# A change to a kernel

A Trainium2 kernel in raw Bass. Each change is traced through the code before it is run; then its result is given, and at the end why.

## The inputs

From the reference program:

~~~python
D_MODEL = 1024
BATCH = 1
SEQ = 256
DEPTH = 1
HEAD_DIM = 64
SB_HEADS = 8
MB_HEADS = 8
SB_WIDTH = SB_HEADS * HEAD_DIM
MB_WIDTH = MB_HEADS * HEAD_DIM
SB_QBLOCK = 128
MB_BLOCK = 256
MB_TOPK = 3
MB_QCHUNK = 64
REL_BUCKETS = 32
REL_MAX_DIST = 128
IN_WIDTH = 3 * SB_WIDTH + 3 * MB_WIDTH + 2 * D_MODEL
N_EXPERTS = 64
N_GROUPS = 8
TOPK_GROUPS = 4
TOPK_EXPERTS = 8
EXPERT_FF = 256
SHARED_FF = 256
ROUTED_SCALE = 2.5
MOE_ROW_BLOCK = 256
N_MOD = 6
EPS = 1e-6
NEG = -1e30
GRID_W = 64
NEG_INF = -1e30
NA_HEADS = 8
NA_HEAD_DIM = 64
NA_WIN_H = 8
NA_WIN_W = 16
NA_QBLOCK_W = 16
NA_BAND_W = NA_QBLOCK_W + NA_WIN_W
NA_WIDTH = NA_HEADS * NA_HEAD_DIM
MLA_HEADS = 8
MLA_QK_NOPE = 64
MLA_QK_ROPE = 32
MLA_V_DIM = 64
MLA_Q_LORA = 256
MLA_KV_LORA = 128
MLA_QBLOCK = 128
MLA_WIDTH = MLA_HEADS * MLA_V_DIM
ROPE_THETA = 10000.0
MIX_WIDTH = NA_WIDTH + MLA_WIDTH
D_IN = 3 * NA_WIDTH + MLA_Q_LORA + MLA_KV_LORA + MLA_QK_ROPE
D_FF = 2816
_drawn_inputs = setup_inputs
def setup_inputs(seed=0):
    out = dict(first_inputs(seed))
    for name, value in second_inputs(seed + 1).items():
        if name != "x":
            out[name + "_2"] = value
    return out
def setup_inputs(seed=0):
    import zlib
    import numpy as np
    out = dict(_drawn_inputs(seed))
    spreads = {}
    factors = {'mla_q_norm_g_2': 2.843, 'ffn2_post_g_2': 3.271}
    for name, (base, spread) in spreads.items():
        noise = np.random.default_rng([zlib.crc32(name.encode()), seed]).standard_normal(out[name].shape)
        drawn = base * np.exp(spread * noise) if base else spread * noise
        out[name] = __import__('jax').numpy.asarray(drawn.astype(out[name].dtype))
    for name, factor in factors.items():
        out[name] = (out[name] * factor).astype(out[name].dtype)
    return out
~~~

## The kernel

This version passes the check below. Parts that the changes do not touch are left out, as marked.

~~~python
import math
from contextlib import ExitStack
import concourse.bass as bass
import numpy as np
from concourse import mybir
ALU = mybir.AluOpType
ACT = mybir.ActivationFunctionType
F32 = mybir.dt.float32
F32R = mybir.dt.float32r
BF16 = mybir.dt.bfloat16
AX = mybir.AxisListType.X
P = 128
T = 256
TB = T // P
D = 1024
DC = D // P
HD = 64
# ... lines 18 to 23 left out
BIG = 1e30
# ... lines 25 to 41 left out
CAP = 96
C_ID, C_TRI, C_MASK, C_MIN, C_NA, C_COS, C_SIN, C_IOTA, C_END = 0, 128, 256, 384, 512, 576, 608, 640, 768
# ... lines 44 to 47 left out
def build(nc, a, out):
    ctx = ExitStack()
    with ctx:
# ... lines 51 to 60 left out
        xt_hi = sb("xt_hi", [P, DC, T], F32R)
        xt_lo = sb("xt_lo", [P, DC, T], F32R)
# ... lines 63 to 71 left out
        con = sb("con", [P, C_END])
        ones = sb("ones", [P, P])
# ... lines 74 to 94 left out
        shift1, gain1 = area(0, D), area(4, D)
        v_tok = area(0, TB * D).rearrange("p (b n) -> p b n", b=TB)
# ... lines 97 to 99 left out
        qT, kT = ([area(24 + 4 * i, 4 * T).rearrange("p (m t) -> p m t", m=4) for i in (0, 2)],
# ... lines 101 to 116 left out
        na_bias = [area(0, NH * T).rearrange("p (h k) -> p h k", h=NH),
                   att[:, 1024:3072].rearrange("p (h k) -> p h k", h=NH)]
        v2 = area(8, TB * 512).rearrange("p (b n) -> p b n", b=TB)
        small = area(18, TB * SMALL).rearrange("p (b n) -> p b n", b=TB)
        qT2 = area(28, 4 * T).rearrange("p (m t) -> p m t", m=4)
        kT2 = area(32, 4 * T).rearrange("p (m t) -> p m t", m=4)
        q_tok = area(36, TB * QW).rearrange("p (b n) -> p b n", b=TB)
        kv_tok = area(42, TB * KVW).rearrange("p (b n) -> p b n", b=TB)
        k_full = area(28, TB * QW).rearrange("p (b n) -> p b n", b=TB)
# ... lines 126 to 131 stand in the diff
        s_buf = [att[:, i * 2 * T:(i + 1) * 2 * T].rearrange("p (h k) -> p h k", h=2) for i in range(2)]
        def pT_sb(k, n):
            return (area(24, 4 * T) if k else att[:, 1024:2048])[:, (n % 2) * 2 * T:(n % 2 + 1) * 2 * T]
        def pair_heads(hp):
            return 4 * (hp // 2) + hp % 2, 4 * (hp // 2) + hp % 2 + 2
        def of_pair(t, hp):
            first = pair_heads(hp)[0]
            return t.rearrange("p (h d) -> p h d", h=NH)[:, first:first + 3:2, :]
        o_mb = att[:, 2048:3072].rearrange("p (b n) -> p b n", b=TB)
# ... lines 141 to 146 left out
        def bank(i):
            return ps[i // 2][:, i % 2, :]
        ident = con[:, C_ID:C_ID + P]
        tri = con[:, C_TRI:C_TRI + P]
        t_dram = nc.dram_tensor("t_scratch", (P, NH, BX), F32, kind="Internal").ap()
        n_dram = nc.dram_tensor("n_scratch", (64, NH, NR), F32, kind="Internal").ap()
        class Stream:
            def __init__(self, tag):
# ... lines 155 to 160 left out
                self.xt_ps, self.xt_hi, self.xt_lo = sem(tag + "xt_ps"), sem(tag + "xt_hi"), sem(tag + "xt_lo")
        M, OV = Stream("m_"), Stream("o_")
        h_ready, x_ready = sem("h_ready"), sem("x_ready")
        in_ = {n: sem("in_" + n) for n in ("c", "x", "con", "bada", "g1", "g2", "relb", "bucket", "rpb",
                                           "tb", "nb", "tw", "nw", "wrt", "rbias", "gains", "post",
                                           "outg", "ff2g")}
        chain_v, chain_a, chain_p = sem("chain_v"), sem("chain_a"), sem("chain_p")
# ... lines 168 to 173 left out
        sb_z, sb_zc, sb_ab, sb_ln, sb_r = sem("sb_z"), sem("sb_zc"), sem("sb_ab"), sem("sb_ln"), sem("sb_r")
        sb_i, sb_t, sb_a, sb_o, sb_oh, sb_ol = (sem("sb_i"), sem("sb_t"), sem("sb_a"), sem("sb_o"),
                                                sem("sb_oh"), sem("sb_ol"))
        s_ps, s_max, s_exp, s_pt, s_ptc, s_o, s_fin = (sem("s_ps"), sem("s_max"), sem("s_exp"),
                                                       sem("s_pt"), sem("s_ptc"), sem("s_o"), sem("s_fin"))
# ... lines 179 to 196 left out
        def dense_w(buf, u, c4, lo, n):
            return buf[:, u, c4 * 512 + lo:c4 * 512 + lo + n]
# ... lines 199 to 207 left out
        tok = [t[:, :, :].rearrange("p c t -> p (c t)").rearrange("p (b c n) -> p b c n", b=TB, c=DC)
               for t in (xt_hi, xt_lo)]
# ... lines 210 to 230 left out
        def _(sp):
# ... lines 232 to 236 left out
            def load_dense(g, src, width=512, chunks=DC):
                half = chunks // 2
                for u in range(2):
                    free_g(g, u=u if dense_before(g) else 1)
                    dst = raw_dense(g, u)[:, 0:half * width].rearrange("p (c n) -> p c n", c=half)
                    sp.dma_start(dst, src[:, u * half:(u + 1) * half, :]).then_inc(M.landed_g[g % 2][u], 16)
# ... lines 243 to 279 left out
            sp.wait_ge(h_ready, 4)
            sp.dma_start(w_rt, a["w_router"][0].rearrange("(p c) n -> p c n", c=DC)).then_inc(in_["wrt"], 16)
            sp.dma_start(rbias, a["router_bias"].to_broadcast([P, E])).then_inc(in_["rbias"], 16)
# ... lines 283 to 300 left out
            for dst, n in ((final_g, "final_g"), (pre1, "ffn1_pre_g_2"), (post1, "ffn1_post_g_2"),
                           (mixpre, "mix_pre_g_2"), (mixpost, "mix_post_g_2")):
                src = a[n].rearrange("(o n) -> o n", o=1) if n == "final_g" else a[n]
                sp.dma_start(dst, src.to_broadcast([P, D])).then_inc(in_["gains"], 16)
# ... lines 305 to 322 left out
            for i, n in enumerate(("na_out_norm_g_2", "mla_out_norm_g_2")):
                sp.dma_start(outg[:, i * 512:(i + 1) * 512], a[n].to_broadcast([P, 512])).then_inc(in_["outg"], 16)
            sp.dma_start(qn_g, a["mla_q_norm_g_2"].to_broadcast([P, 256])).then_inc(in_["outg"], 16)
            sp.dma_start(kvn_g, a["mla_kv_norm_g_2"].to_broadcast([P, 128])).then_inc(in_["outg"], 16)
# ... lines 327 to 335 left out
            sp.dma_start(pre2, a["ffn2_pre_g_2"].to_broadcast([P, D])).then_inc(in_["ff2g"], 16)
            sp.dma_start(post2, a["ffn2_post_g_2"].to_broadcast([P, D])).then_inc(in_["ff2g"], 16)
# ... lines 338 to 342 left out
        def _(pool):
            pool.memset(ones[:, :], 1.0).then_inc(set_up, 1)
# ... lines 345 to 354 left out
            def link(ins):
                steps[0] += 1
                ins.then_inc(chain_p, 1)
                pool.wait_ge(chain_p, steps[0])
            def roots(k, widths):
# ... lines 360 to 362 left out
                for i in range(kinds):
                    link(pool.tensor_scalar(st[:, 20 + i:20 + n:kinds], st[:, 16 + i:16 + n:kinds], 1.0 / widths[i], EPS,
                                            ALU.mult, ALU.add))
# ... lines 366 to 373 left out
            pool.dma_start(n_dram.rearrange("q h x -> h q x"), rpb_pad.unsqueeze(1).to_broadcast([NH, 64, NR]))\
# ... lines 375 to 379 left out
            for b in range(TB):
                v = na_bias[b].rearrange("p h (r c) -> p (h r) c", r=4)
                m = con[:, C_NA:C_NA + 64].unsqueeze(1).to_broadcast([P, 4 * NH, 64])
                pool.tensor_tensor(v, v, m, ALU.add).then_inc(na_ready, 1)
# ... lines 384 to 389 left out
        def _(act):
            chain = [0]
            def link(ins):
                chain[0] += 1
                ins.then_inc(chain_a, 1)
                act.wait_ge(chain_a, chain[0])
            act.dma_start(c_col, a["c"].rearrange("o (p c) -> p (o c)", c=DC)).then_inc(in_["c"], 16)
            act.dma_start(con[:, :], a["con"]).then_inc(in_["con"], 16)
# ... lines 398 to 401 left out
            act.dma_start(g1_in, a["norm1_g"].to_broadcast([P, D])).then_inc(in_["g1"], 16)
            act.dma_start(g2_in, a["norm2_g"].to_broadcast([P, D])).then_inc(in_["g2"], 16)
            def split_hi(g, u, gated_tile=False, it=None, cols=UNIT, S=M, by=2):
                for half in ((0, 1) if gated_tile and u == 0 else () if gated_tile else (u,)):
                    act.wait_ge(S.landed_g[g % 2][half], at(16 * (g // 2 + 1), it, 8 * by))
                if g:
                    act.wait_ge(S.used_g, at(2 * g + u - 1, it, 2 * by))
                if gated_tile:
                    dst = g_hi[:, u, :].rearrange("p (c g n) -> p c g n", c=4, g=2)
                    act.activation(dst, raw_gated(g, u), ACT.Copy).then_inc(S.hi_g, 1)
                else:
                    act.activation(g_hi[:, u, 0:cols], raw_dense(g, u)[:, 0:cols], ACT.Copy).then_inc(S.hi_g, 1)
            def transposed(k, S=M, base=0):
                for q in range(4):
                    act.wait_ge(S.xt_ps, 4 * k + q + 1)
                    act.activation(quarter(xt_hi, q), quarter_bank(base, q), ACT.Copy).then_inc(S.xt_hi, 1)
            def squares(k, srcs, after, count, scratch):
                for i, src in enumerate(srcs):
                    act.wait_ge(after, count if isinstance(count, int) else count[i])
                    ins = act.activation(scratch(i), src, ACT.Square, accum_out=st[:, 16 + i:17 + i])
                ins.then_inc(ss_a, 1)
            def hi_down(d, it=None, S=M, by=2):
                act.wait_ge(S.landed_d[d % 2], at(16 * (d // 2 + 1), it, 8 * by))
                act.wait_ge(S.used_d, at(d + 1, it, by))
                act.activation(d_hi[:, :], raw_d[:, d % 2, :], ACT.Copy).then_inc(S.hi_d, 1)
            def hi_gated(d, it=None, S=M):
                act.wait_ge(S.tr_done, at(d + 1, it, 2))
                act.activation(at_hi[:, :, :].rearrange("p c t -> p (c t)"), bank(6), ACT.Copy)\
# ... lines 430 to 454 left out
            def sparse_phase():
                def gathered(s, k, it=None):
                    act.wait_ge(ga_ps, at(8 + 4 * s + k + 1, it, 16))
                    pair, c = s // 2 + 1, 4 * (s % 2) + k
                    act.activation(xg_hi[:, pair % 2, c:c + 2, :, :].rearrange("p c e r -> p (c e r)"),
                                   fill_bank(s, k)[:, 0:4 * CAP], ACT.Copy).then_inc(xg_a, 1)
                act.wait_ge(M.used_g, 2 * G_SH + 2)
                for b in range(TB):
                    ins = act.activation(tok[0][:, b, :, :], h_chunks[:, b, :, :], ACT.Copy)
                ins.then_inc(tok_hi, 1)
# ... lines 465 to 469 left out
                def rows_down(s, it=None):
                    for n in range(2):
# ... lines 472 to 475 left out
                        act.activation(y_hi[0:CAP, n * 512:(n + 1) * 512], bank(5 + n)[0:CAP, :], ACT.Copy)\
                            .then_inc(y_a, 1)
                def rows_t(s, it=None):
                    act.wait_ge(M.tr_done, at(D_SP + s + 1, it, 4))
                    act.activation(at_hi[:, :, 0:CAP], bank(5)[:, 0:2 * CAP].rearrange("p (c r) -> p c r", c=2),
                                   ACT.Copy).then_inc(M.at_hi, 1)
                def body(s, it=None):
# ... lines 483 to 488 left out
                    act.activation(pickT[0:CAP, s % 2, :], bank(6)[0:CAP, 0:T], ACT.Copy).then_inc(pt_sb, 1)
# ... lines 490 to 505 left out
            def softmaxes(k, kw):
                def copy_pt(n):
# ... lines 508 to 512 left out
                    act.activation(pT_sb(k, n)[:, 0:w], bank(4 + n % 2)[:, 0:w], ACT.Copy).then_inc(s_ptc, 1)
                for i in range(8):
# ... lines 515 to 519 left out
                    for j in range(2):
                        col = 2 * (n % 4) + j
                        ins = act.activation(s_buf[n % 2][:, j, 0:w], s_buf[n % 2][:, j, 0:w], ACT.Exp,
                                             bias=st[:, 32 + col:33 + col], accum_out=st[:, 40 + col:41 + col])
                    ins.then_inc(s_exp, 1)
# ... lines 525 to 529 left out
            mods = (shift1, gain1, gate1, shift2, gain2, gate2)
            squares(0, [x[:, b, :] for b in range(TB)], in_["x"], 16, lambda i: h[:, i, :])
            def ada_out(t):
                act.wait_ge(M.used_g, 2 * t + 2)
                act.activation(mods[t // 2][:, (t % 2) * 512:(t % 2 + 1) * 512], bank(4 + t % 4), ACT.Copy)\
# ... lines 535 to 544 left out
            def win_out(j):
                act.wait_ge(M.used_g, 2 * (G_WIN + j) + 2)
                b0 = 4 + 2 * (j % 2)
                if j in (0, 1, 3, 4):
                    dst = (qT, kT)[j % 3][j // 3][:, 0:2, :].rearrange("p m t -> p (m t)")
                    act.activation(dst, bank(b0), ACT.Copy, scale=0.125 if j % 3 == 0 else 1.0).then_inc(ev_a, 1)
                elif j in (2, 5):
                    act.wait_ge(h_ready, 2)
                    act.activation(v_tok[:, 0, (j // 3) * 512:(j // 3 + 1) * 512], bank(b0), ACT.Copy)\
                        .then_inc(ev_a, 1)
                else:
                    for b in range(TB):
                        act.activation(sig[:, b, (j - 6) * 512:(j - 5) * 512], bank(b0 + b), ACT.Sigmoid)\
                            .then_inc(ev_a, 1)
            for j in range(N_WIN):
                if j:
                    split_hi(G_WIN + j, 0)
# ... lines 562 to 579 stand in the diff
            def heads_t(k, base, count):
                for q in range(count):
                    act.wait_ge(ot_ps, k + q + 1)
                    act.activation(xt_hi[:, base + 2 * q:base + 2 * q + 2, :].rearrange("p c t -> p (c t)"),
                                   bank(q), ACT.Copy).then_inc(ot_hi, 1)
            heads_t(0, 4, 2)
            split_hi(G_WB + 1, 0)
            split_hi(G_WB + 1, 1)
            split_hi(G_WO, 0)
            split_hi(G_WO, 1)
# ... lines 590 to 593 left out
            act.activation(w_rt_hl[0], w_rt, ACT.Copy).then_inc(rt_whi, 1)
# ... lines 595 to 620 left out
            def win2_out(j):
                act.wait_ge(M.used_g, 2 * (G_WIN2 + j) + 2)
                b0 = 4 + 2 * (j % 2)
                if j < 2:
                    dst = (qT2, kT2)[j][:, 0:2, :].rearrange("p m t -> p (m t)")
                    act.activation(dst, bank(b0), ACT.Copy, scale=0.125 if j == 0 else 1.0).then_inc(ev_a, 1)
                elif j == 2:
                    act.activation(v2[:, 0, :], bank(b0), ACT.Copy).then_inc(ev_a, 1)
                else:
                    act.activation(small[:, 0, :], bank(b0)[:, 0:SMALL], ACT.Copy).then_inc(ev_a, 1)
# ... lines 631 to 637 left out
            srcs = [small[:, b, lo:hi] for b in range(TB) for lo, hi in ((0, 256), (256, 384))]
# ... lines 639 to 643 left out
            for q in range(2):
                act.wait_ge(cn_ps, q + 1)
                w = 512 if q == 0 else 256
                act.activation(xt_hi[:, 2 * q:2 * q + w // T, :].rearrange("p c t -> p (c t)"), bank(q)[:, 0:w],
                               ACT.Copy).then_inc(cn_hi, 1)
            act.wait_ge(M.used_g, 2 * G_MLA + 2)
            for i in range(4):
                act.activation(q_tok[:, i // 2, (i % 2) * 384:(i % 2 + 1) * 384], bank(i)[:, 0:384], ACT.Copy)\
                    .then_inc(ev_a, 1)
            for q in range(0, 8, 2):
                act.wait_ge(mt_ps, q + 1)
                dst = (qTm, kTm)[q // 4][0:96, (q % 4) * 2:(q % 4) * 2 + 2, :].rearrange("p h t -> p (h t)")
                act.activation(dst, bank(q % 4)[0:96, :], ACT.Copy).then_inc(mt_ev_a, 1)
# ... lines 657 to 672 left out
        def _(dve):
            chain = [0]
            def link(ins):
                chain[0] += 1
                ins.then_inc(chain_v, 1)
                dve.wait_ge(chain_v, chain[0])
            def split_lo(g, u, gated_tile=False, it=None, cols=UNIT, S=M, by=2):
                dve.wait_ge(S.hi_g, at(2 * g + u + 1, it, 2 * by))
                if gated_tile:
                    hi, lo = (t[:, u, :].rearrange("p (c g n) -> p c g n", c=4, g=2) for t in (g_hi, g_lo))
                    raw = raw_gated(g, u)
                else:
                    hi, lo, raw = g_hi[:, u, 0:cols], g_lo[:, u, 0:cols], raw_dense(g, u)[:, 0:cols]
                dve.tensor_tensor(lo, raw, hi.bitcast(F32), ALU.subtract).then_inc(S.lo_g, 1)
            def transposed(k, S=M, base=0):
                for q in range(4):
                    dve.wait_ge(S.xt_hi, 4 * k + q + 1)
                    dve.tensor_tensor(quarter(xt_lo, q), quarter_bank(base, q), quarter(xt_hi, q).bitcast(F32),
                                      ALU.subtract).then_inc(S.xt_lo, 1)
            def roots(k):
                dve.wait_ge(root_p, k + 1)
            def scaled(dst, src, i, gain):
                return dve.scalar_tensor_tensor(out=dst, in0=src, scalar=st[:, 28 + i:29 + i], in1=gain,
                                                op0=ALU.mult, op1=ALU.mult)
            def lo_down(d, it=None, S=M, by=2):
                dve.wait_ge(S.hi_d, at(d + 1, it, by))
                dve.tensor_tensor(d_lo[:, :], raw_d[:, d % 2, :], d_hi[:, :].bitcast(F32), ALU.subtract)\
                    .then_inc(S.lo_d, 1)
            def lo_gated(d, it=None, S=M):
                dve.wait_ge(S.at_hi, at(d + 1, it, 2))
                hi, lo = (t[:, :, :].rearrange("p c t -> p (c t)") for t in (at_hi, at_lo))
                dve.tensor_tensor(lo, bank(6), hi.bitcast(F32), ALU.subtract).then_inc(S.at_lo, 1)
            def gate(S, q, s, weight=None, it=None):
                for b in range(TB):
# ... lines 707 to 710 left out
                    dve.scalar_tensor_tensor(out=a_sb[:, b, :], in0=silu[:, b, :], scalar=w,
                                             in1=bank(4 + b)[:, FF:2 * FF], op0=ALU.mult, op1=ALU.mult)\
# ... lines 713 to 729 left out
            def pick_rows(pair, it=None):
                if pair >= 2:
                    dve.wait_ge(pt_ps, at(2 * pair - 2, it, 4))
                for e in range(2):
                    for b in range(TB):
                        s = 2 * pair + e
                        r = row_of[:, b, s:s + 1] if it is None else row_of[:, b, bass.ds(it * 4 + s, 1)]
                        ins = dve.tensor_scalar(pick[:, pair % 2, b, e, :], con[:, C_IOTA:C_IOTA + CAP], r, None,
                                                ALU.is_equal)
                ins.then_inc(picked, 1)
            def sparse_phase():
                def gathered(s, k, it=None):
                    dve.wait_ge(ga_ps, at(8 + 4 * s + k + 1, it, 16))
                    pair, c = s // 2 + 1, 4 * (s % 2) + k - 1
                    dve.tensor_copy(xg_lo[:, pair % 2, c:c + 2, :, :].rearrange("p c e r -> p (c e r)"),
# ... lines 745 to 750 left out
                def rows_down(s, it=None):
                    for n in range(2):
                        dve.wait_ge(y_a, at(2 * s + n + 1, it, 8))
                        hi, lo = (t[0:CAP, n * 512:(n + 1) * 512] for t in (y_hi, y_lo))
                        dve.tensor_tensor(lo, bank(5 + n)[0:CAP, :], hi.bitcast(F32), ALU.subtract).then_inc(y_v, 1)
                def rows_t(s, it=None):
                    dve.wait_ge(M.at_hi, at(D_SP + s + 1, it, 4))
                    dve.tensor_tensor(at_lo[:, :, 0:CAP], bank(5)[:, 0:2 * CAP].rearrange("p (c r) -> p c r", c=2),
                                      at_hi[:, :, 0:CAP].bitcast(F32), ALU.subtract).then_inc(M.at_lo, 1)
                def body(s, it=None):
# ... lines 761 to 771 left out
                    dve.scalar_tensor_tensor(out=a_sb[0:CAP, 0, :], in0=silu[0:CAP, 0, :],
                                             scalar=st[0:CAP, 48 + s % 2:49 + s % 2], in1=bank(4)[0:CAP, FF:2 * FF],
                                             op0=ALU.mult, op1=ALU.mult).then_inc(sp_gate, 1)
# ... lines 775 to 788 left out
            def softmaxes(k, kw, bias, scale, dest):
                def finish(n):
# ... lines 791 to 794 left out
                    dve.tensor_tensor(dest(i // 2, i % 2),
                                      bank(6 + n % 2)[:, 0:2 * HD].rearrange("p (h d) -> p h d", h=2),
                                      inv.unsqueeze(2).to_broadcast([P, 2, HD]), ALU.mult).then_inc(s_fin, 1)
                for i in range(8):
# ... lines 799 to 805 left out
                    if bias is None:
                        link(dve.tensor_scalar(s, z, scale, None, ALU.mult))
                    else:
                        link(dve.tensor_tensor(s, z, bias(i // 2, i % 2), ALU.add))
# ... lines 810 to 815 left out
            c_all = c_sil.unsqueeze(2).to_broadcast([P, DC, P])
            link(dve.tensor_copy(xt_hi[:, :, 0:P], c_all))
            dve.tensor_tensor(xt_lo[:, :, 0:P], c_all, xt_hi[:, :, 0:P].bitcast(F32), ALU.subtract).then_inc(c_bc, 1)
            dve.wait_ge(tb_ps, 1)
            dve.tensor_copy(t_bias, bank(0)[0:NH, 0:BX]).then_inc(tb_sb, 1)
            for t in range(N_ADA):
                split_lo(G_ADA + t, 0)
                split_lo(G_ADA + t, 1)
                if t == 5:
                    roots(0)
                    dve.wait_ge(ada_ev, 4)
# ... lines 827 to 836 stand in the diff
            split_lo(G_WIN, 0)
            split_lo(G_WIN, 1)
            transposed(0)
            def win_out(j):
                dve.wait_ge(M.used_g, 2 * (G_WIN + j) + 2)
                src = bank(5 + 2 * (j % 2))
                if j in (0, 1, 3, 4):
                    dst = (qT, kT)[j % 3][j // 3][:, 2:4, :].rearrange("p m t -> p (m t)")
                    dve.tensor_scalar(dst, src, 0.125 if j % 3 == 0 else 1.0, None, ALU.mult).then_inc(ev_v, 1)
                else:
                    dve.tensor_copy(v_tok[:, 1, (j // 3) * 512:(j // 3 + 1) * 512], src).then_inc(ev_v, 1)
            for j in range(N_WIN):
                if j:
                    split_lo(G_WIN + j, 0)
                    split_lo(G_WIN + j, 1)
# ... lines 852 to 883 stand in the diff
            softmaxes(0, lambda b: P * (b + 1), lambda hp, b: mb_bias[:, pair_heads(hp)[0]:pair_heads(hp)[1] + 1:2, P * (1 - b):T], None,
                      lambda hp, b: of_pair(o_mb[:, b, :], hp))
            for q in range(2):
                dve.wait_ge(ot_hi, q + 1)
                hi, lo = (t[:, 4 + 2 * q:6 + 2 * q, :].rearrange("p c t -> p (c t)") for t in (xt_hi, xt_lo))
                dve.tensor_tensor(lo, bank(q), hi.bitcast(F32), ALU.subtract).then_inc(ot_lo, 1)
            split_lo(G_WB + 1, 0)
            split_lo(G_WB + 1, 1)
            for b in range(TB):
                dve.wait_ge(M.used_g, 2 * G_WB + 2)
                link(dve.tensor_tensor(h[:, b, :], ps[b][:, :, :].rearrange("p a n -> p (a n)"), sig[:, b, 0:D],
                                       ALU.mult))
            dve.wait_ge(M.used_g, 2 * (G_WB + 1) + 2)
            for b in range(TB):
                tmp = att[:, b * D:(b + 1) * D]
                link(dve.tensor_tensor(tmp, ps[2 + b][:, :, :].rearrange("p a n -> p (a n)"), sig[:, b, D:2 * D],
                                       ALU.mult))
                dve.tensor_tensor(h[:, b, :], h[:, b, :], tmp, ALU.add).then_inc(h_ready, 1)
# ... lines 902 to 907 left out
            dve.tensor_tensor(w_rt_hl[1], w_rt, w_rt_hl[0].bitcast(F32), ALU.subtract).then_inc(rt_wlo, 1)
            def add_gated(gate, banks, sem_, count):
                dve.wait_ge(sem_, count)
                for b in range(TB):
                    link(dve.tensor_tensor(h[:, b, :], ps[banks // 2 + b][:, :, :].rearrange("p a n -> p (a n)"), gate,
                                           ALU.mult))
                    dve.tensor_tensor(x[:, b, :], x[:, b, :], h[:, b, :], ALU.add).then_inc(x_ready, 1)
            for n in range(2):
                dve.wait_ge(M.used_g, 2 * (G_WO + n) + 2)
                half = slice(n * 512, (n + 1) * 512)
                for b in range(TB):
                    link(dve.tensor_tensor(h[:, b, half], bank(4 + 2 * b + n), gate1[:, half], ALU.mult))
                    ins = dve.tensor_tensor(x[:, b, half], x[:, b, half], h[:, b, half], ALU.add)
                    if n:
                        ins.then_inc(x_ready, 1)
            roots(1)
            for b in range(TB):
                link(scaled(h[:, b, :], x[:, b, :], b, gain2))
                dve.tensor_tensor(h[:, b, :], h[:, b, :], shift2, ALU.add).then_inc(h_ready, 1)
# ... lines 927 to 935 left out
            def route(b):
# ... lines 937 to 941 left out
                link(dve.tensor_tensor(ch, sc, rbias, ALU.add))
                for i in range(NGRP):
                    ins = dve.max(top2[:, 8 * i:8 * i + 8], ch[:, 8 * i:8 * i + 8])
                link(ins)
                t3 = top2.rearrange("p (g k) -> p g k", g=NGRP)
                dve.tensor_tensor(gs[:, 0:8].unsqueeze(2), t3[:, :, 0:1], t3[:, :, 1:2], ALU.add)
# ... lines 948 to 950 left out
                link(dve.tensor_scalar(pen, gr[:, 0:8], -2e38, BIG, ALU.is_lt, ALU.mult))
                link(dve.tensor_scalar(pen, pen, BIG, None, ALU.subtract))
                link(dve.tensor_tensor(cm.rearrange("p (g k) -> p g k", g=NGRP),
                                       ch.rearrange("p (g k) -> p g k", g=NGRP),
                                       pen.unsqueeze(2).to_broadcast([P, NGRP, 8]), ALU.add))
# ... lines 956 to 958 left out
                link(dve.tensor_tensor(sel, sel01(b), sc, ALU.mult))
                link(dve.reduce_sum(tot[:, 0:1], sel, AX))
                link(dve.reciprocal(tot[:, 1:2], tot[:, 0:1]))
                return dve.tensor_scalar(weight(b), sel, tot[:, 1:2], 2.5, ALU.mult, ALU.mult)
# ... lines 963 to 968 left out
            for b in range(TB):
                ins = dve.tensor_tensor(tok[1][:, b, :, :], h_chunks[:, b, :, :], tok[0][:, b, :, :].bitcast(F32),
                                        ALU.subtract)
            ins.then_inc(tok_lo, 1)
            lo_gated(D_SH)
            dve.wait_ge(rt_pos, 1)
            for b in range(TB):
# ... lines 976 to 978 left out
                link(dve.scalar_tensor_tensor(out=fits, in0=pos, scalar=float(CAP), in1=sel01(b),
                                              op0=ALU.is_lt, op1=ALU.mult))
                dve.tensor_tensor(beyond, sel01(b), fits, ALU.subtract)
                dve.tensor_tensor(wf, w, fits, ALU.mult)
                link(dve.scalar_tensor_tensor(out=row, in0=pos, scalar=1.0, in1=fits, op0=ALU.add, op1=ALU.mult))
                dve.tensor_scalar(row, row, 1.0, None, ALU.subtract)
                link(dve.tensor_copy(w_hl[:, b, :, 0:1], wf.unsqueeze(2)))
                dve.tensor_tensor(w_hl[:, b, :, 1:2], wf.unsqueeze(2), w_hl[:, b, :, 0:1].bitcast(F32), ALU.subtract)
                ins = dve.tensor_tensor(w_over[:, b, :], w, wf, ALU.subtract)
            link(ins)
# ... lines 989 to 993 left out
            def over():
                dve.wait_ge(summed, E)
                for b in range(TB):
                    ins = dve.tensor_tensor(h_chunks[:, b, :, :], tok[0][:, b, :, :].bitcast(F32),
                                            tok[1][:, b, :, :].bitcast(F32), ALU.add)
                ins.then_inc(h_again, 1)
# ... lines 1000 to 1006 left out
            for b in range(TB):
                scaled(x[:, b, :], x[:, b, :], b, final_g).then_inc(x_ready, 1)
            def normed(k, gain):
                roots(k)
                for b in range(TB):
                    scaled(h[:, b, :], x[:, b, :], b, gain).then_inc(h_ready, 1)
            def add_normed(k, base, gain, factor):
                roots(k)
                for b in range(TB):
                    src = ps[base + b][:, :, :].rearrange("p a n -> p (a n)")
                    link(scaled(h[:, b, :], src, b, gain))
                    dve.scalar_tensor_tensor(out=x[:, b, :], in0=h[:, b, :], scalar=factor, in1=x[:, b, :],
                                             op0=ALU.mult, op1=ALU.add).then_inc(x_ready, 1)
# ... lines 1020 to 1025 left out
            def win2_out(j):
                dve.wait_ge(M.used_g, 2 * (G_WIN2 + j) + 2)
                src = bank(5 + 2 * (j % 2))
                if j < 2:
                    dst = (qT2, kT2)[j][:, 2:4, :].rearrange("p m t -> p (m t)")
                    dve.tensor_scalar(dst, src, 0.125 if j == 0 else 1.0, None, ALU.mult).then_inc(ev_v, 1)
                elif j == 2:
# ... lines 1033 to 1044 left out
            for b in range(TB):
                scaled(small[:, b, 0:256], small[:, b, 0:256], 2 * b, qn_g)
                ins = scaled(small[:, b, 256:384], small[:, b, 256:384], 2 * b + 1, kvn_g)
            ins.then_inc(cn_ready, 1)
# ... lines 1049 to 1053 left out
            for q in range(2):
                dve.wait_ge(cn_hi, q + 1)
                w = 512 if q == 0 else 256
                hi, lo = (t[:, 2 * q:2 * q + w // T, :].rearrange("p c t -> p (c t)") for t in (xt_hi, xt_lo))
                dve.tensor_tensor(lo, bank(q)[:, 0:w], hi.bitcast(F32), ALU.subtract).then_inc(cn_lo, 1)
# ... lines 1059 to 1063 left out
            for b in range(TB):
# ... lines 1065 to 1067 left out
                cos, sin = (con[:, c + 16 * b:c + 16 * b + 16] for c in (C_COS, C_SIN))
                def wide(t):
                    return t.unsqueeze(1).to_broadcast([P, NH, 16])
                tmp = [rope_t[:, i, b, :].rearrange("p (h n) -> p h n", h=NH) for i in range(4)]
                q1, q2 = q3[:, :, 64:80], q3[:, :, 80:96]
                dve.tensor_tensor(tmp[0], q1, wide(cos), ALU.mult)
                dve.tensor_tensor(tmp[1], q2, wide(sin), ALU.mult)
                dve.tensor_tensor(tmp[2], q2, wide(cos), ALU.mult)
                link(dve.tensor_tensor(tmp[3], q1, wide(sin), ALU.mult))
                dve.tensor_tensor(q1, tmp[0], tmp[1], ALU.subtract)
                link(dve.tensor_tensor(q2, tmp[2], tmp[3], ALU.add))
# ... lines 1079 to 1086 left out
                dve.tensor_tensor(k3[:, :, 80:96], wide(t16[2]), wide(t16[3]), ALU.add).then_inc(roped, 1)
# ... lines 1088 to 1093 left out
            for i in range(4):
                hv = h[:, i // 2, (i % 2) * 512:(i % 2 + 1) * 512]
                ins = scaled(hv, hv, i, outg[:, (i % 2) * 512:(i % 2 + 1) * 512])
                if i % 2:
                    ins.then_inc(h_ready, 1)
# ... lines 1099 to 1110 left out
        def _(pe):
            PASSES = ((0, 0), (0, 1), (1, 0))
            def transposes(k, S=M, base=0):
                for q in range(4):
                    b = q // 2
                    if S is M:
                        pe.wait_ge(h_ready, 2 * k + b + 1)
                    for i in range(4):
                        ins = pe.transpose(bank(base + q)[:, i * P:(i + 1) * P], h[:, b, 4 * (q % 2) + i:D:DC], ident)
                    ins.then_inc(S.xt_ps, 1)
            def fresh(k, b, u):
                if k is not None:
                    pe.wait_ge(M.xt_lo, 4 * k + 2 * b + u + 1)
# ... lines 1124 to 1167 left out
            def down(S, d, b, it=None, stop=False):
                pe.wait_ge(S.at_lo, at(d + 1, it, 2))
                pe.wait_ge(S.lo_d, at(d + 1, it, 2))
                for m in range(2):
                    for c in range(2):
                        for k, (i, w) in enumerate(PASSES):
                            last = pe.matmul(bank(2 * b + m), (at_hi, at_lo)[i][:, c, b * P:(b + 1) * P],
                                             (d_hi, d_lo)[w][:, c * D + m * 512:c * D + (m + 1) * 512],
                                             start=False, stop=stop and c == 1 and k == 2, skip_group_check=True)
                if b == TB - 1:
                    last.then_inc(S.used_d, 1)
            def zero_sums():
                for i in range(4):
                    last = pe.matmul(bank(i), zeros[:, 0:P], zeros[:, :], start=True, stop=False,
                                     skip_group_check=True)
# ... lines 1183 to 1195 left out
            def sparse_phase():
                def fill(s, k, it=None):
                    pair, c = s // 2 + 1, 4 * (s % 2) + k - k % 2
# ... lines 1199 to 1201 left out
                    elif s >= 0 and k % 2:
                        pe.wait_ge(xg_a, at((n + 1) // 2, it, 8))
                    elif s >= 0:
                        pe.wait_ge(xg_v, at(n // 2, it, 8))
                    if s % 2 == 0 and k == 0:
                        pe.wait_ge(picked, at(pair + 1, it, 2))
                    for i in range(2):
                        for b in range(TB):
                            last = pe.matmul(fill_bank(s, k)[:, i * 2 * CAP:(i + 1) * 2 * CAP], tok[k % 2][:, b, c + i, :],
                                             pick[:, pair % 2, b, :, :].rearrange("p e r -> p (e r)"),
# ... lines 1212 to 1231 left out
                def scatter(s, it=None):
                    for m in range(2):
                        pe.wait_ge(y_v, at(2 * s + m + 1, it, 8))
                        for b in range(TB):
                            for k, t in enumerate((y_hi, y_lo)):
                                last = pe.matmul(bank(2 * b + m), pickT[0:CAP, s % 2, b * P:(b + 1) * P],
                                                 t[0:CAP, m * 512:(m + 1) * 512], start=False,
                                                 stop=it is None and s == E - 1 and k == 1, skip_group_check=True)
# ... lines 1240 to 1295 left out
            def softmaxes(k, kw, scores, values):
# ... lines 1297 to 1317 left out
                def output(n):
# ... lines 1319 to 1323 left out
                    for j in range(2):
                        for c in range(cs):
                            o = (j * cs + c) * P
                            last = pe.matmul(bank(6 + n % 2)[:, j * HD:(j + 1) * HD], pT_sb(k, n)[:, o:o + P],
# ... lines 1328 to 1343 left out
            for t in range(N_ADA):
                out_ = bank(4 + t % 4)
                if t >= 4:
                    pe.wait_ge(ada_ev, t - 3)
                pe.matmul(out_, ones[0:1, :], b_ada_row[0:1, t * 512:(t + 1) * 512], start=True, stop=False,
                          skip_group_check=True)
                for u in range(2):
                    pe.wait_ge(M.lo_g, 2 * t + u + 1)
                    last = rows(out_, 0, range(4 * u, 4 * u + 4), lambda w, i: w[:, u, i * 512:(i + 1) * 512],
                                512, False, u == 1)
                    last.then_inc(M.used_g, 1)
            pe.wait_ge(in_["con"], 16)
            pe.wait_ge(tb_sb, 1)
            transposes(0)
            pe.wait_ge(M.xt_lo, 4)
            pe.wait_ge(ada_ev, N_ADA)
            for j in range(N_WIN):
                b0 = 4 + 2 * (j % 2)
                if j >= 2:
                    pe.wait_ge(ev_a, EV_A[G_WIN + j - 2])
                    pe.wait_ge(ev_v, EV_V[G_WIN + j - 2])
                if j in (0, 1, 3, 4):
                    features(G_WIN + j, b0)
                else:
# ... lines 1368 to 1400 stand in the diff
            softmaxes(0, lambda b: P * (b + 1), mb_scores,
                      lambda hd, c: v_tok[:, c, 512 + hd * HD:512 + (hd + 1) * HD])
            pe.wait_ge(s_fin, 8)
            pe.wait_ge(sb_ol, 4)
            for q in range(2):
                for m in (2 * q, 2 * q + 1):
                    for b in range(TB):
                        o = ((m % 2) * TB + b) * P
                        last = pe.transpose(bank(q)[:, o:o + P], o_mb[:, b, m * P:(m + 1) * P], ident)
# ... lines 1410 to 1425 left out
            for b in range(TB):
                pe.wait_ge(M.xt_lo, 8 + 2 * b + 2)
                for c in range(DC):
                    for k, (i, w) in enumerate(PASSES):
                        last = pe.matmul(bank(7)[:, b * E:(b + 1) * E], (xt_hi, xt_lo)[i][:, c, b * P:(b + 1) * P],
# ... lines 1431 to 1436 left out
            before = con[:, C_MASK:C_MASK + P]
            pe.matmul(bank(7)[:, 0:E], before, rt[:, 8 * E:9 * E], start=True, stop=True)
            pe.matmul(bank(7)[:, E:2 * E], before, rt[:, 9 * E:10 * E], start=True, stop=False)
            pe.matmul(bank(7)[:, E:2 * E], ones[:, :], rt[:, 8 * E:9 * E], start=False, stop=True).then_inc(rt_pos, 1)
# ... lines 1441 to 1444 left out
            pe.matmul(bank(5)[0:1, 0:1], st[:, 52:53], ones[:, 0:1], start=True, stop=True).then_inc(rt_tot, 1)
            pe.wait_ge(rt_flag, 1)
            sparse_phase()
            def over():
                pe.wait_ge(h_again, 1)
                transposes(0, OV, 4)
                pe.wait_ge(OV.xt_lo, 4)
# ... lines 1452 to 1456 left out
            pe.wait_ge(M.xt_lo, 16)
# ... lines 1458 to 1460 left out
            pe.wait_ge(M.xt_lo, 20)
# ... lines 1462 to 1472 left out
            def na_scores(hd, b):
                r, m = slice((hd % 2) * 64, (hd % 2) * 64 + 64), hd // 2
                return qT2[r, m, b * P:(b + 1) * P], kT2[r, m, :]
            softmaxes(1, lambda b: T, na_scores, lambda hd, c: v2[:, c, hd * HD:(hd + 1) * HD])
# ... lines 1477 to 1493 left out
            for q in range(8):
# ... lines 1495 to 1497 left out
                for j in range(2):
                    hd = (q % 4) * 2 + j
                    for b in range(TB):
                        o = (j * TB + b) * P
                        last = pe.transpose(bank(q % 4)[0:96, o:o + P], src[:, b, hd * 96:(hd + 1) * 96], ident)
# ... lines 1503 to 1505 left out
            softmaxes(2, lambda b: T, lambda hd, b: (qTm[0:96, hd, b * P:(b + 1) * P], kTm[0:96, hd, :]),
                      lambda hd, c: kv_tok[:, c, hd * 128 + 64:hd * 128 + 128])
# ... lines 1508 to 1511 left out
            pe.wait_ge(M.xt_lo, 28)
# ... lines 1513 to 1524 left out
def constants():
    con = np.zeros((P, C_END), np.float32)
    i = np.arange(P)
    con[:, C_ID:C_ID + P] = np.eye(P)
    con[:, C_TRI:C_TRI + P] = i[:, None] >= i[None, :]
    past = i[:, None] < i[None, :]
    con[:, C_MASK:C_MASK + P] = past
    con[:, C_MIN:C_MIN + P] = np.where(past, BIG, -BIG)
# ... lines 1533 to 1535 left out
    con[:, C_IOTA:C_IOTA + P] = i[None, :]
    con[:, C_NA:C_NA + 64] = np.tile(np.where(inside, 0.0, -BIG), (2, 1))
# ... lines 1538 to 1540 left out
    for b in range(TB):
        con[:, C_COS + 16 * b:C_COS + 16 * (b + 1)] = np.cos(ang[b * P:(b + 1) * P])
        con[:, C_SIN + 16 * b:C_SIN + 16 * (b + 1)] = np.sin(ang[b * P:(b + 1) * P])
    return con
# ... lines 1545 to 1549 left out
def kernel(**inputs):
# ... lines 1551 to 1555 left out
    arrays["con"] = constants()
# ... lines 1557 to 1563 left out
~~~

## The check

Each version is built for the chip and then run in the instruction-level simulator with its race detector on. The run must end, and the outputs must be finite and agree with the reference within bounds. A version can fail by a data race, a semaphore race, a deadlock, NaN or inf, wrong values, a read of memory that it has not written, or a refusal by the build. The simulator fills memory that was never written with NaN and refuses most reads of bytes that still belong to an earlier tile.

## Change 1, to the kernel above

~~~diff
--- before.py
+++ after.py
@@ -126,6 +126,8 @@
         qTm = area(0, NH * T).rearrange("p (h t) -> p h t", h=NH)
         kTm = att[:, 1024:3072].rearrange("p (h t) -> p h t", h=NH)
         rope_t = area(24, 4 * TB * NH * 16).rearrange("p (i b n) -> p i b n", i=4, b=TB)
+        def of_group(t, g):
+            return t[:, g % 2 * 768:(g % 2 + 1) * 768]
         z_sb = h[:, :, :].rearrange("p b n -> p (b n)")[:, 0:4 * 384]
         l_sb = att[:, 0:1536]
         p_sb = att[:, 1536:3072]
@@ -562,18 +564,32 @@
                     split_hi(G_WIN + j, 1)
                     win_out(j - 1)
             win_out(N_WIN - 1)
+            def sb_scores(g):
+                for i in range(2):
+                    act.wait_ge(sb_z, 2 * g + i + 1)
+                    act.activation(of_group(z_sb, g)[:, i * 384:(i + 1) * 384], bank(2 * (g % 2) + i)[:, 0:384],
+                                   ACT.Copy).then_inc(sb_zc, 1)
+            def sb_out(g):
+                act.wait_ge(sb_o, g + 1)
+                act.activation(xt_hi[:, g, :], bank(2 * (g % 2))[:, 0:T], ACT.Copy).then_inc(sb_oh, 1)
             for half in range(2):
-                for i in range(4):
-                    act.wait_ge(sb_z, 4 * half + i + 1)
-                    act.activation(z_sb[:, i * 384:(i + 1) * 384], bank(i)[:, 0:384], ACT.Copy).then_inc(sb_zc, 1)
-                act.wait_ge(sb_ab, half + 1)
-                link(act.activation(l_sb, l_sb, ACT.Exp))
-                act.activation(l_sb, l_sb, ACT.Ln, bias=1.0).then_inc(sb_ln, 1)
-                act.wait_ge(sb_t, half + 1)
-                act.activation(p_sb, p_sb, ACT.Exp).then_inc(sb_a, 1)
-                for i in range(2):
-                    act.wait_ge(sb_o, 2 * half + i + 1)
-                    act.activation(xt_hi[:, 2 * half + i, :], bank(i)[:, 0:T], ACT.Copy).then_inc(sb_oh, 1)
+                pair = (2 * half, 2 * half + 1)
+                for g in pair:
+                    if half:
+                        sb_out(g - 2)
+                    sb_scores(g)
+                for g in pair:
+                    act.wait_ge(sb_ab, g + 1)
+                    ins = act.activation(of_group(l_sb, g), of_group(l_sb, g), ACT.Exp)
+                    ins.then_inc(chain_a, 1)
+                for g in pair:
+                    act.wait_ge(chain_a, g + 1)
+                    act.activation(of_group(l_sb, g), of_group(l_sb, g), ACT.Ln, bias=1.0).then_inc(sb_ln, 1)
+                for g in pair:
+                    act.wait_ge(sb_t, g + 1)
+                    act.activation(of_group(p_sb, g), of_group(p_sb, g), ACT.Exp).then_inc(sb_a, 1)
+            sb_out(2)
+            sb_out(3)
             split_hi(G_WB, 0)
             split_hi(G_WB, 1)
             softmaxes(0, lambda b: P * (b + 1))
@@ -827,10 +843,10 @@
                     dve.wait_ge(in_["g1"], 16)
                     link(dve.scalar_tensor_tensor(out=gain1, in0=gain1, scalar=1.0, in1=g1_in,
                                                   op0=ALU.add, op1=ALU.mult))
-                    for b in range(TB):
-                        link(scaled(h[:, b, :], x[:, b, :], b, gain1))
-                    for b in range(TB):
-                        dve.tensor_tensor(h[:, b, :], h[:, b, :], shift1, ALU.add).then_inc(h_ready, 1)
+                elif t in (6, 8):
+                    link(scaled(h[:, (t - 6) // 2, :], x[:, (t - 6) // 2, :], (t - 6) // 2, gain1))
+                elif t in (7, 9):
+                    dve.tensor_tensor(h[:, (t - 7) // 2, :], h[:, (t - 7) // 2, :], shift1, ALU.add).then_inc(h_ready, 1)
             dve.wait_ge(ada_ev, 10)
             dve.wait_ge(in_["g2"], 16)
             dve.scalar_tensor_tensor(out=gain2, in0=gain2, scalar=1.0, in1=g2_in, op0=ALU.add, op1=ALU.mult)
@@ -852,32 +868,41 @@
                     if j <= 6:
                         win_out(j - 1)
             dve.wait_ge(in_["tw"], 16)
+            def sb_out(g):
+                dve.wait_ge(sb_oh, g + 1)
+                dve.tensor_tensor(xt_lo[:, g, :], bank(2 * (g % 2))[:, 0:T], xt_hi[:, g, :].bitcast(F32),
+                                  ALU.subtract).then_inc(sb_ol, 1)
+            def masked(t, g, mask, op):
+                for c in (0, 2):
+                    d3 = of_group(t, g).rearrange("p (i c q) -> p i c q", i=2, c=3)[:, :, c, :]
+                    ins = dve.tensor_tensor(d3, d3, con[:, mask:mask + P].unsqueeze(1).to_broadcast([P, 2, P]), op)
+                return ins
             for half in range(2):
-                dve.wait_ge(sb_zc, 4 * half + 4)
-                dve.scalar_tensor_tensor(out=l_sb, in0=z_sb, scalar=-1.0, in1=z_sb, op0=ALU.mult, op1=ALU.min)\
-                    .then_inc(sb_ab, 1)
-                dve.wait_ge(sb_ln, half + 1)
-                link(dve.scalar_tensor_tensor(out=l_sb, in0=z_sb, scalar=0.0, in1=l_sb, op0=ALU.max, op1=ALU.add))
-                for c in (0, 2):
-                    d3 = l_sb.rearrange("p (i c q) -> p i c q", i=4, c=3)[:, :, c, :]
-                    ins = dve.tensor_tensor(d3, d3, con[:, C_MASK:C_MASK + P].unsqueeze(1).to_broadcast([P, 4, P]),
-                                            ALU.mult)
-                ins.then_inc(sb_r, 1)
-                for i in range(4):
-                    dve.wait_ge(sb_i, 4 * half + i + 1)
-                    ins = dve.scalar_tensor_tensor(out=p_sb[:, i * 384:(i + 1) * 384], in0=bank(4 + i)[:, 0:384],
-                                                   scalar=-1.0, in1=z_sb[:, i * 384:(i + 1) * 384],
-                                                   op0=ALU.mult, op1=ALU.add)
-                link(ins)
-                for c in (0, 2):
-                    d3 = p_sb.rearrange("p (i c q) -> p i c q", i=4, c=3)[:, :, c, :]
-                    ins = dve.tensor_tensor(d3, d3, con[:, C_MIN:C_MIN + P].unsqueeze(1).to_broadcast([P, 4, P]),
-                                            ALU.min)
-                ins.then_inc(sb_t, 1)
-                for i in range(2):
-                    dve.wait_ge(sb_oh, 2 * half + i + 1)
-                    dve.tensor_tensor(xt_lo[:, 2 * half + i, :], bank(i)[:, 0:T],
-                                      xt_hi[:, 2 * half + i, :].bitcast(F32), ALU.subtract).then_inc(sb_ol, 1)
+                pair = (2 * half, 2 * half + 1)
+                for g in pair:
+                    if half:
+                        sb_out(g - 2)
+                    z, l = of_group(z_sb, g), of_group(l_sb, g)
+                    dve.wait_ge(sb_zc, 2 * g + 2)
+                    dve.scalar_tensor_tensor(out=l, in0=z, scalar=-1.0, in1=z, op0=ALU.mult, op1=ALU.min)\
+                        .then_inc(sb_ab, 1)
+                for g in pair:
+                    z, l = of_group(z_sb, g), of_group(l_sb, g)
+                    dve.wait_ge(sb_ln, g + 1)
+                    link(dve.scalar_tensor_tensor(out=l, in0=z, scalar=0.0, in1=l, op0=ALU.max, op1=ALU.add))
+                    masked(l_sb, g, C_MASK, ALU.mult).then_inc(sb_r, 1)
+                for g in pair:
+                    for i in range(2):
+                        dve.wait_ge(sb_i, 2 * g + i + 1)
+                        lo = i * 384
+                        ins = dve.scalar_tensor_tensor(out=of_group(p_sb, g)[:, lo:lo + 384],
+                                                       in0=bank(4 + 2 * (g % 2) + i)[:, 0:384], scalar=-1.0,
+                                                       in1=of_group(z_sb, g)[:, lo:lo + 384],
+                                                       op0=ALU.mult, op1=ALU.add)
+                    link(ins)
+                    masked(p_sb, g, C_MIN, ALU.min).then_inc(sb_t, 1)
+            sb_out(2)
+            sb_out(3)
             split_lo(G_WB, 0)
             split_lo(G_WB, 1)
             dve.wait_ge(in_["tb"], 16)
@@ -1368,33 +1393,44 @@
                     dense(G_WIN + j, (b0, b0 + 1))
             pe.wait_ge(ev_a, EV_A[G_WIN + N_WIN - 1])
             pe.wait_ge(ev_v, EV_V[G_WIN + N_WIN - 1])
+            def sb_scores(g):
+                if g >= 2:
+                    pe.wait_ge(sb_ol, g - 1)
+                for i in range(2):
+                    r = slice(i * 64, i * 64 + 64)
+                    out_ = bank(2 * (g % 2) + i)
+                    pe.matmul(out_[:, 0:T], kT[0][r, g, 0:P], qT[0][r, g, :], start=True, stop=True)
+                    pe.matmul(out_[:, T:384], kT[0][r, g, P:T], qT[0][r, g, P:T], start=True, stop=True)\
+                        .then_inc(sb_z, 1)
+            def sb_sums(g):
+                pe.wait_ge(sb_r, g + 1)
+                for i in range(2):
+                    r0, r1 = (of_group(l_sb, g)[:, i * 384 + lo:i * 384 + hi] for lo, hi in ((0, T), (T, 384)))
+                    out_ = bank(4 + 2 * (g % 2) + i)
+                    pe.matmul(out_[:, T:384], tri, r1, start=True, stop=True)
+                    pe.matmul(out_[:, 0:T], tri, r0, start=True, stop=False, skip_group_check=True)
+                    pe.matmul(out_[:, P:T], ones[:, :], r1, start=False, stop=True, skip_group_check=True)\
+                        .then_inc(sb_i, 1)
+            def sb_out(g):
+                pe.wait_ge(sb_a, g + 1)
+                for i in range(2):
+                    hd = 2 * g + i
+                    out_ = bank(2 * (g % 2))[i * 64:i * 64 + 64, :]
+                    vs = [v_tok[:, b, hd * HD:(hd + 1) * HD] for b in range(TB)]
+                    p = of_group(p_sb, g)[:, i * 384:(i + 1) * 384]
+                    pe.matmul(out_[:, 0:T], vs[0], p[:, 0:T], start=True, stop=False, skip_group_check=True)
+                    last = pe.matmul(out_[:, P:T], vs[1], p[:, T:384], start=False, stop=True, skip_group_check=True)
+                last.then_inc(sb_o, 1)
             for half in range(2):
-                if half:
-                    pe.wait_ge(sb_ol, 2)
-                for i in range(4):
-                    hd = 4 * half + i
-                    r, m = slice((hd % 2) * 64, (hd % 2) * 64 + 64), hd // 2
-                    pe.matmul(bank(i)[:, 0:T], kT[0][r, m, 0:P], qT[0][r, m, :], start=True, stop=True)
-                    pe.matmul(bank(i)[:, T:384], kT[0][r, m, P:T], qT[0][r, m, P:T], start=True, stop=True)\
-                        .then_inc(sb_z, 1)
-                pe.wait_ge(sb_r, half + 1)
-                for i in range(4):
-                    r0, r1 = l_sb[:, i * 384:i * 384 + T], l_sb[:, i * 384 + T:(i + 1) * 384]
-                    pe.matmul(bank(4 + i)[:, T:384], tri, r1, start=True, stop=True)
-                    pe.matmul(bank(4 + i)[:, 0:T], tri, r0, start=True, stop=False, skip_group_check=True)
-                    pe.matmul(bank(4 + i)[:, P:T], ones[:, :], r1, start=False, stop=True, skip_group_check=True)\
-                        .then_inc(sb_i, 1)
-                pe.wait_ge(sb_a, half + 1)
-                for i in range(4):
-                    hd = 4 * half + i
-                    out_ = bank(i // 2)[(hd % 2) * 64:(hd % 2) * 64 + 64, :]
-                    vs = [v_tok[:, b, hd * HD:(hd + 1) * HD] for b in range(TB)]
-                    pe.matmul(out_[:, 0:T], vs[0], p_sb[:, i * 384:i * 384 + T], start=True, stop=False,
-                              skip_group_check=True)
-                    last = pe.matmul(out_[:, P:T], vs[1], p_sb[:, i * 384 + T:(i + 1) * 384], start=False, stop=True,
-                                     skip_group_check=True)
-                    if i % 2:
-                        last.then_inc(sb_o, 1)
+                pair = (2 * half, 2 * half + 1)
+                for g in pair:
+                    if half:
+                        sb_out(g - 2)
+                    sb_scores(g)
+                for g in pair:
+                    sb_sums(g)
+            sb_out(2)
+            sb_out(3)
             def mb_scores(hd, b):
                 r, m = slice((hd % 2) * 64, (hd % 2) * 64 + 64), hd // 2
                 return qT[1][r, m, b * P:(b + 1) * P], kT[1][r, m, 0:P * (b + 1)]
~~~

### Trace

1. The hunks in order.
 - Setup: `of_group(t, g)` takes 768 of 1536 columns of `z_sb`, `l_sb` or `p_sb`.
 - ACT: the half loop over four heads becomes groups of two heads. Semaphores are `sb_z`, `sb_zc`, `sb_ab`, `chain_a`, `sb_ln`, `sb_t`, `sb_a`, `sb_o`, `sb_oh`; banks 0..3.
 - DVE ada loop: the scaling and shifting of `h` move from t = 5 to t = 6..9.
 - DVE stick-breaking: the same grouping, with `masked`; banks 0, 2 and 4..7.
 - PE: `sb_scores`, `sb_sums`, `sb_out`. Output banks go from 0 and 1 to 0 and 2.

2. Ada hunk. `mods` has six entries with two t each, so `N_ADA` is 12 and t = 6..9 all occur. At t = 5 `gain1` is linked. At t = 6 `link(scaled(h[:, 0, :], ...))` runs, and t = 7 adds `shift1` and raises `h_ready` to 1. Trips t = 8 and 9 do block 1, giving 2. Is the scale column `st[:, 28 + i]` still that of `roots(0)`? The next printed DVE roots is `roots(1)`, far later. PE's `transposes(0)` comes after all ada matmuls, so a later `h_ready` only delays it. `v_tok` overlies `shift1`, but ACT's first write waits `h_ready` 2. This hunk closes.

3. Shapes and indices. `g % 2 * 768` gives 0:768 or 768:1536. The view `i=2, c=3` has 2·3·128 = 768 columns. Heads are 2g and 2g+1, the partition slice is i·64 and the chunk is g, which equals the removed `hd // 2`. `xt_hi[:, g, :]` equals the old `2 * half + i`. The values agree.

4. Does `chain_a` still order Exp before Ln? Exp for g = 0 and 1 gives 1 and 2; the Ln waits are `g + 1` = 1 and 2. The second half gives 3 and 4 with waits 3 and 4. ACT is strict FIFO, so count g+1 means that group's Exp completed. The helper's `chain[0]` is no longer advanced, which would matter only to another ACT `link`; no printed ACT line has one, and the omitted lines cannot be judged.

5. Deadlock, first half. PE issues scores 0 and 1, then waits `sb_r` 1. ACT copies to `sb_zc` 4. DVE waits `sb_zc` 2 and 4 and raises `sb_ab` to 2. ACT runs Exp and Ln, so `sb_ln` reaches 2; DVE raises `sb_r`; PE sums raise `sb_i` to 4; DVE raises `sb_t` to 2; ACT raises `sb_a` to 2.
 Second half: PE `sb_out(0)` raises `sb_o` to 1, ACT `sb_oh` to 1, DVE `sb_ol` to 1, and PE `sb_scores(2)` waits `sb_ol` 1. ACT then copies to `sb_zc` 6, which DVE waits before its `sb_out(1)`. PE's `sb_out(1)` needs only `sb_a` 2, and `sb_scores(3)` waits `sb_ol` 2. There is no cycle. The tail `sb_out(2)`, `sb_out(3)` takes `sb_a` 3 and 4.

6. Buffer reuse.
 - Does ACT overwrite `z_sb` group 0 for g = 2 while DVE still reads it? DVE's last read precedes `sb_t` 1, which ACT waited for.
 - `l_sb` group 0 is rewritten after DVE waited `sb_i` 2, when PE's sums had read it.
 - `p_sb` group 0 is rewritten after DVE's `sb_out(0)`, which follows `sb_oh` 1 and hence `sb_o` 1, when PE had read it.
 Group 1 is symmetric with counts 2 and 4. All three close.

7. Banks inside the loop. `sb_out(0)` overwrites bank 0 after `sb_a` 1, hence after the `sb_zc` copies. `sb_scores(2)` overwrites banks 0 and 1 after `sb_ol` 1, when ACT and DVE have both read bank 0. Bank 2 follows the same with `sb_ol` 2. Banks 4..7 are rewritten for g = 2, 3 after `sb_r` 3 and 4, behind DVE's earlier reads. The two output heads sit in different quadrants, so one `start=True` does not clear the other's bits, per the Trainium skill's PSUM page. The loop is clean.

8. The exit remains. The final `sb_out(3)` writes `bank(2 * (g % 2))` = bank 2, and ACT and then DVE read it after `sb_o` 4. PE goes straight on to `softmaxes(0, ...)`; the printed lines between them only define `mb_scores`. PE's `pe.wait_ge(sb_ol, 4)` stands after that call, before the transposes into `bank(q)` with q = 0, 1. What protects bank 2 during the first softmax scores?

9. Which banks do those scores use? The scores lines are left out, but the neighbours show transposed probabilities in `bank(4 + n % 2)` and outputs in `bank(6 + n % 2)`. In the old code the last outputs lay in banks 0 and 1, still to be read by ACT and DVE when PE entered softmaxes. So scores n = 0 and 1 either avoided banks 0 and 1, leaving 2 and 3, or an unseen wait guarded them. The explicit `sb_ol` 4 just before banks 0 and 1 are reused fits the first reading: the outputs were parked there across the softmax.

10. Follow that reading. PE issues scores n = 0 into bank 2 directly behind `sb_out(3)`. ACT's `sb_out(3)` must first wait `sb_o` 4, copy `xt_hi[:, 3, :]`, and then DVE subtracts from bank 2. No printed wait on `sb_oh` or `sb_ol` lies between, so PE writes a bank that two engines are reading. The skill's PSUM page calls that a collision, which the chip does not arbitrate. Under the other reading, with a hidden guard on `sb_ol` 4, the move to bank 2 is harmless.

11. Weighing. Counts, shapes, reuse within the groups and deadlock all close. The exposed place is the output of group 3, moved from bank 1 to bank 2 with its only printed PE guard after the softmax. The forecast is a data race on that bank, with real doubt because the scores lines are not printed.

Verdict before the run: it fails with a data race (chance of passing: 45 in 100).

### Result

The version failed with a data race.

~~~text
PsumBankConflict: PSUM bank conflict (core 0): Activation READ(bank2_3) and the earlier PE WRITE(bank2_3) both use PSUM bank 2, partitions 0-31, and nothing orders them: the earlier instruction is PE instruction #1047 and engine Activation is only synchronized with PE instructions through #1045.
Prior Instruction I-4424 :  PE Matmult out=[dt.float32@bank2_3_set+128:[[1024, 128], [1, 128]]] in=[dt.float32@arena_set+9472:[[14336, 64], [1, 128]], dt.float32@arena_set+8448:[[14336, 64], [1, 128]]] start_tensor_calc=True stop_tensor_calc=True tile_size=(64, 128) tile_position=(0, 0)  update:S[s_ps]++1
Current Instruction I-855 : ACT Activation wait:S[sb_o]>=4 out=[dt.float32r@xt_hi_set+768:[[2048, 128], [1, 256]]] in=[dt.float32@bank2_3_set:[[1024, 128], [1, 256]], 0, 1, 0] func=ActivationFunctionType.Copy  update:S[sb_oh]++1
~~~

## Trying a fix

Steps 8 to 10 found this. PE #1047, with `s_ps`, is the first softmax score in bank 2; the Activation waiting `sb_o` 4 is `sb_out(3)`, synchronized only through #1045. PE needs `sb_ol` 4 before `softmaxes`, covering both readers and preserving the grouping.

~~~diff
--- before.py
+++ after.py
@@ -1435,4 +1435,5 @@
                 r, m = slice((hd % 2) * 64, (hd % 2) * 64 + 64), hd // 2
                 return qT[1][r, m, b * P:(b + 1) * P], kT[1][r, m, 0:P * (b + 1)]
+            pe.wait_ge(sb_ol, 4)
             softmaxes(0, lambda b: P * (b + 1), mb_scores,
                       lambda hd, c: v_tok[:, c, 512 + hd * HD:512 + (hd + 1) * HD])
~~~

Count 4 means DVE finished its last subtraction, itself after ACT's copy, so bank 2 is free before the first score. ACT and DVE both reach `sb_out(3)` ahead of their softmaxes and need only `sb_o` 4 from PE, so no cycle appears. The remaining doubt is a hidden second fault, such as a left-out ACT `link` whose `chain_a` count no longer fits. That seems unlikely. Chance of passing: 89 in 100.

The patched version passed the check.

The run confirms that the added wait closes the reported conflict; the patched version was not run on a chip. It cures the fault, but the first scores can no longer overlap the readers of group 3. Giving that group's output bank 1 in all three `sb_out` helpers is another place to mend; it relies on the left-out scores lines keeping off bank 1. "the first softmax score" is loose: `bank2_3_set+128` starts at column 128, so #1046 likely wrote the columns before it.

## Why change 1 failed

The Trainium skill's PSUM page gives the rule: two engines in one bank and quadrant must be ordered. Before the change the last two outputs lay in banks 0 and 1. In the printed lines PE next reuses these for the transposes, after the wait for their readers; that the scores keep off them is inferred, since their lines are left out. On a chip, overlap in time raises `PSUM_COLLISION`, and a score landing first would also overwrite unread output. Harm on a chip: not run.

The trace in hindsight. The forecast was right, and steps 8 to 10 decided it. Step 9 inferred from neighbouring banks that the scores use 2 and 3, since the scores lines are left out; the message confirms bank 2. Its other reading, a hidden guard on `sb_ol` 4, is settled against: the message finds nothing ordering the score's write with ACT's read, which such a PE wait would rule out. Step 10 named both ACT and DVE as readers; only ACT's read is reported. Step 4's doubt about `chain[0]` rests on left-out ACT lines; the patched version keeps that code and passes in the simulator.

To carry over. When a regrouping moves a loop's last PSUM output to another bank, check which banks the next phase writes and whether a wait for the readers stands before its first write to that bank.
